# A change to a kernel

A Trainium2 kernel in Tile for eight cores. Each change is traced through the code before it is run; then its result is given, and at the end why.

## The inputs

From the reference program:

~~~python
D_MODEL = 1024
BATCH = 1
SEQ = 512
DEPTH = 1
N_META = 16
CONV_DIM = 512
CONV_WIDTH = 31
RET_HEADS = 4
RET_DK = 128
RET_DV = 256
RET_CHUNK = 128
ROPE_BASE = 10000.0
PEER_HEADS = 8
PEER_NKEYS = 128
PEER_NEXPERTS = PEER_NKEYS * PEER_NKEYS
PEER_DKEY = 256
PEER_TOPK = 16
PEER_BLOCK = 256
EPS = 1e-6
QK_W = RET_HEADS * RET_DK
V_W = RET_HEADS * RET_DV
IN_COLS = 2 * CONV_DIM + 2 * QK_W + 2 * V_W + 2 * D_MODEL
SPLIT_POINTS = (
    CONV_DIM,
    2 * CONV_DIM,
    2 * CONV_DIM + QK_W,
    2 * CONV_DIM + 2 * QK_W,
    2 * CONV_DIM + 2 * QK_W + V_W,
    2 * CONV_DIM + 2 * QK_W + 2 * V_W,
    2 * CONV_DIM + 2 * QK_W + 2 * V_W + D_MODEL,
)
kernel_name = "hybrid_conv_retention_peer_block"
_drawn_inputs = setup_float32
def setup_float32(seed: int = 0) -> dict:
    key = jax.random.key(0)
    ks = jax.random.split(key, 20)
    f32 = jnp.float32
    nrm = lambda k, shape, s: jax.random.normal(k, shape, f32) * s
    return {
        "x": nrm(ks[0], (BATCH, SEQ, D_MODEL), 1.0),
        "meta_tokens": nrm(ks[1], (N_META, D_MODEL), 1.0),
        "norm_mix_g": 1.0 + nrm(ks[2], (DEPTH, D_MODEL), 0.01),
        "w_in": nrm(ks[3], (DEPTH, D_MODEL, IN_COLS), D_MODEL ** -0.5),
        "conv_dw_w": nrm(ks[4], (DEPTH, CONV_WIDTH, CONV_DIM), CONV_WIDTH ** -0.5),
        "conv_dw_b": nrm(ks[5], (DEPTH, CONV_DIM), 0.01),
        "conv_ln_g": 1.0 + nrm(ks[6], (DEPTH, CONV_DIM), 0.01),
        "conv_ln_b": nrm(ks[7], (DEPTH, CONV_DIM), 0.01),
        "conv_proj_w": nrm(ks[8], (DEPTH, CONV_DIM, D_MODEL), CONV_DIM ** -0.5),
        "ret_proj_w": nrm(ks[9], (DEPTH, V_W, D_MODEL), V_W ** -0.5),
        "w_out": nrm(ks[10], (DEPTH, D_MODEL, D_MODEL), D_MODEL ** -0.5),
        "norm_ffn_g": 1.0 + nrm(ks[11], (DEPTH, D_MODEL), 0.01),
        "peer_w_q": nrm(ks[12], (DEPTH, D_MODEL, PEER_HEADS * PEER_DKEY), D_MODEL ** -0.5),
        "peer_sub_keys": nrm(ks[13], (DEPTH, PEER_HEADS, 2, PEER_NKEYS, PEER_DKEY // 2), (PEER_DKEY // 2) ** -0.5),
        "peer_u": nrm(ks[14], (DEPTH, PEER_NEXPERTS, D_MODEL), D_MODEL ** -0.5),
        "peer_v": nrm(ks[15], (DEPTH, PEER_NEXPERTS, D_MODEL), 0.5),
        "norm_final_g": 1.0 + nrm(ks[16], (D_MODEL,), 0.01),
    }
def setup_float32(seed=0):
    import zlib
    import numpy as np
    out = dict(_drawn_inputs(seed))
    spreads = {}
    factors = {'conv_dw_b': 7.789,
     'conv_ln_g': 53.616,
     'conv_ln_b': 56.031,
     'norm_final_g': 187.903,
     'norm_mix_g': 8.53,
     'norm_ffn_g': 21.161}
    for name, (base, spread) in spreads.items():
        noise = np.random.default_rng([zlib.crc32(name.encode()), seed]).standard_normal(out[name].shape)
        drawn = base * np.exp(spread * noise) if base else spread * noise
        out[name] = __import__('jax').numpy.asarray(drawn.astype(out[name].dtype))
    for name, factor in factors.items():
        out[name] = (out[name] * factor).astype(out[name].dtype)
    return out
def setup_inputs():
    return {k: jnp.asarray(v).astype(jnp.bfloat16) for k, v in setup_float32(0).items()}
~~~

## The kernel

This version passes the check below. Parts that the changes do not touch are left out, as marked.

~~~python
import numpy as np
import ml_dtypes
from concourse import bass, mybir
F32 = mybir.dt.float32
F16 = mybir.dt.float16
BF = mybir.dt.bfloat16
U16 = mybir.dt.uint16
AF = mybir.ActivationFunctionType
OP = mybir.AluOpType
AX = mybir.AxisListType
EIGHT = ("core_a", "core_b", "hbm")
G8 = [list(range(8))]
EPS = 1e-6
NEG = -3.0e38
ET = mybir.EngineType
BLOCKS = [(0, 1, 16), (1, 2, 8), (2, 4, 5), (4, 8, 3), (8, 16, 1)]
NC_ = sum((b - a) * n for a, b, n in BLOCKS)
def input_shard_spec():
    return {
        "conv_dw_w": (None, None, EIGHT),
        "conv_dw_b": (None, EIGHT),
        "peer_w_q": (None, None, EIGHT),
        "peer_sub_keys": (None, EIGHT, None, None, None),
        "peer_u": (None, EIGHT, None),
        "peer_v": (None, EIGHT, None),
    }
def _consts():
    half = 64
    freqs = (10000.0 ** (-np.arange(half, dtype=np.float32) / half)).astype(np.float32)
    ang = np.arange(528, dtype=np.float32)[None, :] * np.concatenate([freqs, freqs])[:, None]
    cos, sin = np.cos(ang), np.sin(ang)
    sin[:64] *= -1.0
    iota = np.tile(np.arange(128, dtype=np.float32), (128, 1))
    ident = np.eye(128, dtype=np.float32)
    perm = np.roll(np.eye(128, dtype=np.float32), 64, axis=1)
    idst = np.tile(np.eye(64, dtype=np.float32), (2, 1))
    sel = np.zeros((128, 3, 240), np.float32)
    for q in range(3):
        for k in range(16):
            sel[q * 16 + k, q, 112 + k] = 1.0
    ca = np.concatenate([cos, sin, perm, idst], axis=1).astype(np.float16)
    cb = np.concatenate([iota, sel.reshape(128, 720)], axis=1).astype(np.float16)
    p, f = np.arange(128)[:, None], np.arange(528)[None, :]
    ms = []
    for h in range(4):
        lg = np.log(1.0 - 2.0 ** (-5.0 - h))
        ms.append(np.where(f >= p, np.exp(lg * np.maximum(f - p, 0)), 0.0) * 128 ** -0.5)
    return ca, cb, np.concatenate(ms, 0).astype(ml_dtypes.bfloat16), ident
def kernel(tc, ins, outs):
    nc = tc.nc
    out = outs[0]
    V, S, P, T, SY = nc.vector, nc.scalar, nc.gpsimd, nc.tensor, nc.sync
    x, meta = ins["x"], ins["meta_tokens"]
    ca_np, cb_np, ms_np, id_np = _consts()
    ca_d = nc.inline_tensor(ca_np, "ca")
    cb_d = nc.inline_tensor(cb_np, "cb")
    ms_d = nc.inline_tensor(ms_np, "retmask")
    idb_d = nc.inline_tensor(id_np.astype(ml_dtypes.bfloat16), "identb")
    idh_d = nc.inline_tensor(id_np.astype(np.float16), "identh")
    with tc.sbuf_pool(name="sb", bufs=1) as sb, tc.psum_pool(name="ps", bufs=8) as pp:
        def bank(shape, dt=F32, name="bank"):
            return pp.tile(shape, dt, name=name, tag="bank")
        def t2k(shape, dt, name):
            return sb.tile(shape, dt, name=name, tag="t2", bufs=5)
        def t1k(shape, dt, name):
            return sb.tile(shape, dt, name=name, tag="t1", bufs=8)
        turn = [0]
        sent = []
        NOSYNC = mybir.DependencyInfo(mybir.DependencyClass.NoSync, mybir.DependencyReason.DATA)
        def xchg(dst, src, **kw):
            red = "reduce" in kw
            turn[0] += 1
            with tc.collective(replica_groups=G8, shared_outs=[dst], shared_ins=[src] if red else [], sems=1, stream=turn[0] % 4) as cc:
                (recv,) = cc.sems
                n = cc.remote_dma_broadcast_einops(dst, src, remote_sem=recv, **kw)
                if sent:
                    tc.add_manual_dep(cc.last_trigger.ins, sent[-1].ins.name, NOSYNC, reason="send in turn")
                sent.append(cc.last_trigger)
                cc.wait_inc(recv, n, acquire=[dst], acquire_for_writing=[src] if red else [])
        pid = SY.partition_id()
        SYNC = mybir.DependencyInfo(mybir.DependencyClass.Sync, mybir.DependencyReason.DATA)
        def after(a, b):
            tc.add_manual_dep(a.ins, b.ins.name, SYNC, reason="pace the loads")
        paced = []
        def pload(dst, src, gate=None, ahead=3):
            d = SY.dma_start(out=dst, in_=src)
            if gate is not None:
                after(d, gate)
            if len(paced) >= ahead:
                after(d, paced[-ahead])
            paced.append(d)
        man = tc.manual_schedule(engines={ET.PE, ET.SP, ET.Activation, ET.DVE})
        man.__enter__()
        eps = sb.tile([128, 1], F32, name="eps")
        V.memset(eps[:], EPS)
        junk = sb.tile([128, 1], F32, name="junk")
        def table(f):
            S.activation(junk[:], eps[:], f)
        table(AF.Sqrt)
        wrm = sb.tile([128, 512], BF, name="wrm", tag="t1", bufs=8)
        V.memset(wrm[:], 0.0)
        def warm(n):
            pw = bank([128, 512])
            for _ in range(n):
                T.matmul(pw[:], lhsT=wrm[:, 0:128], rhs=wrm[:], start=True, stop=True)
        xall = sb.tile([128, 5, 1024], BF, name="xall", tag="T16a")
        xsq = sb.tile([128, 5, 1024], BF, name="xsq", tag="T16b")
        XO = [1, 2, 3, 4, 0]
        for i in XO:
            n = 16 if i == 0 else 128
            SY.dma_start(out=xall[:n, i, :], in_=meta[:, :] if i == 0 else x[0, (i - 1) * 128 : i * 128, :])
        idh = sb.tile([128, 128], F16, name="idh")
        S.dma_start(out=idh[:], in_=idh_d[:, :])
        idb = sb.tile([128, 128], BF, name="idb")
        S.dma_start(out=idb[:], in_=idb_d[:, :])
        ca = sb.tile([128, ca_np.shape[1]], F16, name="ca")
        cosT, sinT, perm, idst = [ca[:, a:b] for a, b in ((0, 528), (528, 1056), (1056, 1184), (1184, 1248))]
        cb = sb.tile([128, cb_np.shape[1]], F16, name="cb")
        iota = cb[:, 0:128]
        sel = cb[0:48, 128:848].rearrange("p (q c) -> p q c", q=3)
        mhalf = sb.tile([128, 1], F32, name="mhalf")
        V.memset(mhalf[:], -0.5)
        vr1 = sb.tile([8, 128], BF, name="vr1")
        S.dma_start(out=vr1[:], in_=ins["norm_mix_g"][0, :].rearrange("(k p) -> k p", p=128))
        cwr = sb.tile([16, 128], BF, name="cwr")
        V.memset(cwr[:], 0.0)
        cw = ins["conv_dw_w"][0]
        P.dma_start(out=cwr[:, 0:64], in_=cw[0:31:2, :])
        P.dma_start(out=cwr[0:15, 64:128], in_=cw[1:31:2, :])
        vr64 = sb.tile([17, 64], BF, name="vr64")
        P.dma_start(out=vr64[0:8], in_=ins["conv_ln_g"][0, :].rearrange("(k p) -> k p", p=64))
        P.dma_start(out=vr64[8:16], in_=ins["conv_ln_b"][0, :].rearrange("(k p) -> k p", p=64))
        P.dma_start(out=vr64[16:17], in_=ins["conv_dw_b"][0, :].rearrange("(k p) -> k p", p=64))
        vr2 = sb.tile([16, 128], BF, name="vr2")
        P.dma_start(out=vr2[0:8], in_=ins["norm_ffn_g"][0, :].rearrange("(k p) -> k p", p=128))
        P.dma_start(out=vr2[8:16], in_=ins["norm_final_g"][:].rearrange("(k p) -> k p", p=128))
        def vflip(src, k, p, name, dt=BF):
            t = sb.tile([p, k], dt, name=name)
            pt = bank([p, k], BF)
            T.transpose(pt[:], src, idb[:k, :k])
            V.tensor_copy(t[:], pt[:])
            return t
        def ones(k, m, v, dt, name):
            t = sb.tile([k, m], dt, name=name)
            V.memset(t[:], v)
            return t
        o512h = ones(64, 64, 1.0 / 512, F16, "o512h")
        o512c = ones(64, 1, 1.0 / 512, BF, "o512c")
        o1c = ones(128, 1, 1.0, BF, "o1c")
        o1f = ones(64, 128, 1.0, F32, "o1f")
        o1b = ones(128, 128, 1.0, BF, "o1b")
        eps64 = ones(128, 1, EPS / 64, F32, "eps64")
        hp = sb.tile([128, 544], F16, name="hp")
        V.memset(hp[:], 0.0)
        def isqrt(dst, src, scale, bias):
            S.activation(dst, src, AF.Sqrt, scale=scale, bias=bias)
            V.reciprocal(dst, dst)
        w_in = ins["w_in"][0].rearrange("(k p) n -> p k n", p=128)
        wg = sb.tile([128, 8, 896], BF, name="wg", tag="T16d")
        cols = [
# ... lines 161 to 168 left out
        uT = sb.tile([128, 8, 16, 128], BF, name="uT")
        ud = ins["peer_u"][0].rearrange("(a p) d -> p a d", p=128)
        urs = {}
        def uload(a, gate=None):
            if a % 4 == 0:
                big = a == 8
                urs[a // 4] = sb.tile([128, 4, 1024], BF, name="ur", tag="T16d" if big else "E8", bufs=1 if big else 2)
            pload(urs[a // 4][:, a % 4, :], ud[:, a, :], gate=gate)
        done = [0]
        def utrans():
            a = done[0]
            done[0] += 1
            pt = bank([128, 8, 128], BF)
            for k in range(8):
                T.transpose(pt[:, k, :], urs[a // 4][:, a % 4, k * 128 : (k + 1) * 128], idb[:])
            return a, pt
        def uevac(a, pt, e=None):
            (e or (V.tensor_copy if a % 2 == 0 else S.copy))(uT[:, :, a, :], pt[:])
        def ufill(n, e=None):
            for _ in range(n):
                uevac(*utrans(), e)
        for j, (o, sl, n) in enumerate(cols):
            SY.dma_start(out=wg[:, :, o : o + n], in_=w_in[:, :, sl])
            if j == 3:
                SY.dma_start(out=ca[:], in_=ca_d[:, :])
        rmask = sb.tile([128, 528], BF, name="rmask")
        SY.dma_start(out=rmask[:], in_=ms_d[bass.ds((pid // 2) * 128, 128), :])
        xo = t2k([64, 1024], BF, "xo")
        SY.dma_start(out=xo[:], in_=x[0, bass.ds(pid * 64, 64), :])
        kr = t2k([128, 2, 128], BF, "kr")
        SY.dma_start(out=kr[:], in_=ins["peer_sub_keys"][0, 0].rearrange("q k d -> k q d"))
        xnT = sb.tile([128, 8, 528], F16, name="xnT", tag="X8", bufs=1)
        rss = {}
        def xstat(i):
            n = 16 if i == 0 else 128
            ss = sb.tile([128, 1], F32, name="ss", tag="ss", bufs=5)
            if i == 1:
                V.scalar_tensor_tensor(xsq[:n, i, :], xall[:n, i, :], 1.0, xall[:n, i, :], OP.mult, OP.mult, accum_out=ss[:n])
            else:
                S.activation(xsq[:n, i, :], xall[:n, i, :], AF.Square, accum_out=ss[:n])
            rs = sb.tile([128, 1], F32, name="rs", tag="rs", bufs=5)
            S.activation(rs[:n], ss[:n], AF.Sqrt, scale=1.0 / 1024, bias=eps[:n])
            rss[i] = rs
        for i in XO[:4]:
            xstat(i)
        drs = {}
        def xdiag(i):
            n = 16 if i == 0 else 128
            drs[i] = sb.tile([128, 128], F16, name="dr", tag="dr", bufs=3)
            V.reciprocal(rss[i][:n], rss[i][:n])
            (V if i in (1, 2) else P).tensor_scalar(drs[i][:n, :n], idh[:n, :n], rss[i][:n], None, OP.mult)
        def xmm(i):
            n = 16 if i == 0 else 128
            pts = [bank([128, 4, 128]) for _ in range(2)]
            for kk in range(8):
                T.matmul(pts[kk // 4][:, kk % 4, :n], lhsT=xall[:n, i, kk * 128 : (kk + 1) * 128], rhs=drs[i][:n, :n], start=True, stop=True)
            return pts
        def xev(i, pts, hf):
            n = 16 if i == 0 else 128
            o = 0 if i == 0 else 16 + (i - 1) * 128
            pt = pts[hf]
            if i in (3, 4) and hf == 1:
                for k in range(4):
                    kk = 4 * hf + k
                    S.activation(xnT[:, kk, o : o + n], pt[:, k, :n], AF.Copy, scale=g1f[:, kk : kk + 1])
            else:
                V.tensor_tensor(xnT[:, 4 * hf : 4 * hf + 4, o : o + n], pt[:, :, :n], g1T[:, 4 * hf : 4 * hf + 4].unsqueeze(2).to_broadcast([128, 4, n]), OP.mult)
        warm(9)
        xdiag(XO[0])
        g1T = vflip(vr1[:], 8, 128, "g1T")
        g1f = sb.tile([128, 8], F32, name="g1f")
        V.tensor_copy(g1f[:], g1T[:])
        zka = []
        def zk_half(h):
            if h == 0:
                zka.append(bank([128, 512]))
            for k in range(8):
                T.matmul(zka[0][:, 256 * h : 256 * h + 256], lhsT=wg[:, k, 256:384], rhs=xnT[:, k, 16 + 256 * h : 272 + 256 * h], start=(k == 0), stop=(k == 7))
        x1 = xmm(1)
        warm(2)
        xdiag(2)
        x2 = xmm(2)
        warm(1)
        xev(1, x1, 0)
        xev(1, x1, 1)
        xdiag(3)
        x3 = xmm(3)
        warm(1)
        xev(2, x2, 0)
        xev(2, x2, 1)
        xdiag(4)
        x4 = xmm(4)
        zk_half(0)
        xev(3, x3, 0)
        xev(3, x3, 1)
        xev(4, x4, 0)
        xev(4, x4, 1)
        dg = t2k([128, 16, 64], F16, "dg")
        cbf = sb.tile([64, 1], F32, name="cbf")
        cp = sb.tile([64, 8, 1024], BF, name="cp", tag="T16a")
        cpd = ins["conv_proj_w"][0].rearrange("(r p) n -> p r n", p=64)
        rp = sb.tile([128, 8, 1024], BF, name="rp", tag="T16b")
        rpd = ins["ret_proj_w"][0].rearrange("(r p) n -> p r n", p=128)
        wo = sb.tile([128, 8, 1024], BF, name="wo", tag="T16c")
        wod = ins["w_out"][0].rearrange("(r p) n -> p r n", p=128)
        wq = sb.tile([128, 8, 256], BF, name="wq")
        wqd = ins["peer_w_q"][0].rearrange("(k p) n -> p k n", p=128)
        for c in range(4):
            pload(rp[:, 2 * c : 2 * c + 2, :], rpd[:, 2 * c : 2 * c + 2, :])
# ... lines 278 to 286 left out
        kT = sb.tile([128, 2, 128], BF, name="kT")
        xoT = sb.tile([128, 8, 64], BF, name="xoT")
        def zT(o, lo=16, hi=528, mid=None):
            a = bank([128, hi - lo])
            for k in range(8):
                T.matmul(a[:], lhsT=wg[:, k, o : o + 128], rhs=xnT[:, k, lo:hi], start=(k == 0), stop=(k == 7))
                if k == 3 and mid is not None:
                    mid()
            return a
        def rot(zz):
            dst = t1k([128, 528], F16, "rotd")
            t1 = t1k([128, 528], F16, "rtmp1")
            t2 = t1k([128, 528], F16, "rtmp2")
            def piece(a, b):
                V.tensor_tensor(t2[:, a:b], zz[:, a:b], cosT[:, a:b], OP.mult)
                sw = bank([128, 512])
                T.matmul(sw[:, : b - a], lhsT=perm, rhs=zz[:, a:b], start=True, stop=True)
                V.tensor_tensor(t1[:, a:b], sw[:, : b - a], sinT[:, a:b], OP.mult)
                V.tensor_tensor(dst[:, a:b], t1[:, a:b], t2[:, a:b], OP.add)
            return dst, piece
        xstat(XO[4])
        zk_half(1)
        zk = t1k([128, 528], F16, "zz")
        S.copy(zk[:, 16:528], zka[0][:])
        table(AF.Tanh)
        wT = vflip(cwr[:], 16, 128, "wT")
        v64 = vflip(vr64[:], 17, 64, "v64")
        lgT, lbT = v64[:, 0:8], v64[:, 8:16]
        V.tensor_copy(cbf[:], v64[:, 16:17])
        v2 = vflip(vr2[:], 16, 128, "v2")
        g2T, gfT = v2[:, 0:8], v2[:, 8:16]
        xdiag(0)
        V.scalar_tensor_tensor(dg[:], idst.unsqueeze(1).to_broadcast([128, 16, 64]), 0.5, wT[:].unsqueeze(2).to_broadcast([128, 16, 64]), OP.mult, OP.mult)
        za = zT(0)
        tb = t1k([64, 528], F16, "tb")
        S.activation(tb[:, 16:528], za[64:128, :], AF.Tanh, scale=0.5)
        x0 = xmm(0)
        kr_, krot = rot(zk)
        krot(16, 528)
        xev(0, x0, 0)
        xev(0, x0, 1)
        zqp = zT(128)
        zkb = zT(256, 0, 16)
        zb = zT(0, 0, 16)
        zq = t1k([128, 528], F16, "zz")
        S.copy(zq[:, 16:528], zqp[:])
        S.copy(zk[:, 0:16], zkb[:])
        S.activation(tb[:, 0:16], zb[64:128, :], AF.Tanh, scale=0.5)
        V.scalar_tensor_tensor(hp[0:64, 30:542], tb[:, 16:528], 1.0, za[0:64, :], OP.add, OP.mult)
        jt = [(0, 16)] + [(16 + 128 * m, 128) for m in range(4)]
        vv = sb.tile([128, 5, 128], BF, name="vv")
        def vproj(i):
            j0, n = jt[i]
            pv = bank([128, 128])
            for k in range(8):
                T.matmul(pv[:n, :], lhsT=xnT[:, k, j0 : j0 + n], rhs=wg[:, k, 384:512], start=(k == 0), stop=(k == 7))
            S.copy(vv[:n, i, :], pv[:n, :])
        vproj(0)
        vproj(1)
        qr_, qrot = rot(zq)
        qrot(16, 528)
        krot(0, 16)
        V.scalar_tensor_tensor(hp[0:64, 14:30], tb[:, 0:16], 1.0, zb[0:64, :], OP.add, OP.mult)
        for i in range(2, 5):
            vproj(i)
        sc = sb.tile([128, 5, 512], BF, name="sc", tag="E5", bufs=1)
        for i in (1, 2, 3, 4, 0):
            j0, n = jt[i]
            lo = 0 if i == 0 else 128 * (i - 1)
            w = 512 - lo
            ps = bank([128, 512])
            T.matmul(ps[:n, :w], lhsT=kr_[:, j0 : j0 + n], rhs=qr_[:, 16 + lo : 528], start=True, stop=True)
            mk = rmask[:n, 16:528] if i == 0 else rmask[:, 0:w]
            V.tensor_tensor(sc[:n, i, :w], ps[:n, :w], mk, OP.mult)
            if i == 1:
                V.tensor_copy(hp[64:128, 13:541], hp[0:64, 14:542])
        e8 = lambda ap: ap.rearrange("p (s t) -> p s t", s=8)
        pc = bank([64, 512])
        for j in range(16):
            T.matmul(pc[:], lhsT=dg[:, j, :], rhs=hp[:, 2 * j : 2 * j + 512], start=(j == 0), stop=(j == 15))
        cvs = t1k([64, 512], F16, "cvs")
        S.activation(cvs[:], pc[:], AF.Identity, bias=cbf[:])
        cvr = t1k([64, 8, 64], F16, "cvr")
        xchg(cvr[:], cvs[:], rearrange="R p (S t) -> S p R t", sizes={"S": 8})
        po = bank([128, 512])
        for i, (j0, n) in enumerate(jt):
            lo = 0 if i == 0 else 128 * (i - 1)
            w = 512 - lo
            T.matmul(po[:, lo:512], lhsT=vv[:n, i, :], rhs=sc[:n, i, :w], start=(i == 0), stop=(i == 4))
        os_ = t1k([128, 512], BF, "os")
        S.copy(os_[:], po[:])
        orc = t1k([128, 8, 64], BF, "orc")
        xchg(orc[:], os_[:], rearrange="R p (S t) -> S p R t", sizes={"S": 8})
        ga = zT(512)
        gs = t1k([128, 512], F16, "gs")
        S.activation(gs[:], ga[:], AF.Tanh, scale=0.5)
        sgg = t1k([128, 8, 64], BF, "sgg")
        pm = bank([64, 64])
        for r in range(8):
            T.matmul(pm[:], lhsT=o512h[:], rhs=cvr[:, r, :], start=(r == 0), stop=(r == 7))
        mean = sb.tile([64, 64], F16, name="mean")
        V.tensor_copy(mean[:], pm[:])
        xc = t1k([64, 8, 64], F16, "xc")
        bc64 = lambda ap: ap.unsqueeze(1).to_broadcast([64, 8, 64])
        V.tensor_tensor(xc[:], cvr[:], bc64(mean[:]), OP.subtract)
        V.scalar_tensor_tensor(sgg[:], e8(gs[:]), 1.0, e8(ga[:]), OP.add, OP.mult)
        grc = t1k([128, 8, 64], BF, "grc")
        xchg(grc[:], sgg[:], rearrange="R p S t -> S p R t")
        sq = t1k([64, 8, 64], BF, "sq")
        S.activation(sq[:], xc[:], AF.Square)
        xg = t2k([64, 8, 64], F32, "xg")
        V.tensor_tensor(xg[:], xc[:], lgT.unsqueeze(2).to_broadcast([64, 8, 64]), OP.mult)
        sqo = t1k([128, 8, 64], BF, "sqo")
        S.activation(sqo[:], orc[:], AF.Square)
        snd = t2k([128, 8, 2, 64], F16, "snd")
        rv = sb.tile([64, 1], F32, name="rv")
        r4 = sb.tile([64, 4], F32, name="r4")
        dv = sb.tile([64, 64], F32, name="dv")
        d4 = sb.tile([64, 4, 64], F32, name="d4", tag="t1", bufs=8)
        rso = bank([128, 4, 64])
        def lnvar():
            pv_ = bank([64, 1])
            for r in range(8):
                T.matmul(pv_[:], lhsT=sq[:, r, :], rhs=o512c[:], start=(r == 0), stop=(r == 7))
            V.tensor_scalar(rv[:], pv_[:], EPS, None, OP.add)
            P.tensor_tensor(rv[:], rv[:], mhalf[:64], OP.pow)
            V.tensor_scalar(dv[:], idh[:64, :64], rv[:], None, OP.mult)
        def rsob():
            V.tensor_tensor(d4[:], idh[:64, :64].unsqueeze(1).to_broadcast([64, 4, 64]), r4[:].unsqueeze(2).to_broadcast([64, 4, 64]), OP.mult)
            T.matmul(rso[:], lhsT=o1f[:], rhs=d4[:], start=True, stop=True)
        def gate(hf, mid):
            a = zT(640 + 128 * hf, mid=mid)
            S.activation(snd[:, :, hf, :], e8(a[:]), AF.Tanh, scale=0.5)
        gate(0, lnvar)
        pbc = bank([64, 64])
        T.matmul(pbc[:], lhsT=o1f[:, :64], rhs=dv[:], start=True, stop=True)
        pm2 = bank([64, 4])
        for h in range(4):
            for q in range(2):
                T.matmul(pm2[:, h : h + 1], lhsT=sqo[:, 2 * h + q, :], rhs=o1c[:], start=(q == 0), stop=(q == 1))
        V.tensor_scalar(r4[:], pm2[:], 1.0 / 64, 4 * EPS, OP.mult, OP.add)
        P.tensor_tensor(r4[:], r4[:], mhalf[:64].to_broadcast([64, 4]), OP.pow)
        V.tensor_tensor(xg[:], xg[:], bc64(pbc[:]), OP.mult)
        xl = t1k([64, 8, 64], F16, "xl")
        V.tensor_tensor(xl[:], xg[:], lbT.unsqueeze(2).to_broadcast([64, 8, 64]), OP.add)
        th_ = t1k([64, 8, 64], F16, "th_")
        S.activation(th_[:], xl[:], AF.Tanh, scale=0.5)
        gate(1, None)
        rsob()
        rcv = sb.tile([128, 8, 2, 64], F16, name="rcv")
        xchg(rcv[:], snd[:], rearrange="R p S q t -> S p R q t")
        og = t2k([128, 8, 64], F32, "og")
        V.tensor_tensor(og[:], orc[:], grc[:], OP.mult)
        q4 = lambda ap: ap.rearrange("p (h q) t -> p h q t", q=2)
        oa = t1k([128, 8, 64], F16, "oa")
        V.tensor_tensor(q4(oa[:]), q4(og[:]), rso[:].unsqueeze(2).to_broadcast([128, 4, 2, 64]), OP.mult)
        cva = t1k([64, 8, 64], F16, "cva")
        V.scalar_tensor_tensor(cva[:], th_[:], 1.0, xl[:], OP.add, OP.mult)
        table(AF.Sqrt)
        for a in range(8, 12):
            uload(a)
        pt = bank([128, 2, 128], BF)
        for j in range(2):
            T.transpose(pt[:, j, :], kr[:, j, :], idb[:])
        S.copy(kT[:], pt[:])
        pt = bank([128, 8, 64], BF)
        for k in range(8):
            T.transpose(pt[:, k, :], xo[:, k * 128 : (k + 1) * 128], idb[:64, :64])
        S.copy(xoT[:], pt[:])
        m1 = t2k([128, 8, 64], F32, "m1")
        m2 = t2k([128, 8, 64], F32, "m2")
        mg = t1k([128, 8, 64], F16, "mg")
        as8 = lambda ap: ap.rearrange("p (r q) t -> p r q t", q=2)
        prt = bank([128, 8, 64])
        def rproj(m0, m1_):
            for m in range(m0, m1_):
                for r in range(8):
                    T.matmul(prt[:, m, :], lhsT=rp[:, r, m * 128 : (m + 1) * 128], rhs=oa[:, r, :], start=(r == 0), stop=(r == 7))
        rproj(0, 8)
        V.scalar_tensor_tensor(as8(m2[:]), rcv[:, 4:8], 1.0, as8(prt[:]), OP.add, OP.mult)
        pcv = [bank([128, 4, 64]) for _ in range(2)]
        for m in range(8):
            for r in range(8):
                T.matmul(pcv[m // 4][:, m % 4, :], lhsT=cp[:, r, m * 128 : (m + 1) * 128], rhs=cva[:, r, :], start=(r == 0), stop=(r == 7))
        for hf in range(2):
            sl = slice(4 * hf, 4 * hf + 4)
            V.scalar_tensor_tensor(as8(m1[:, sl]), rcv[:, 2 * hf : 2 + 2 * hf], 1.0, as8(pcv[hf][:]), OP.add, OP.mult)
            V.scalar_tensor_tensor(mg[:, sl], m1[:, sl], 0.5, m2[:, sl], OP.mult, OP.add)
        h2 = sb.tile([128, 8, 64], F32, name="h2")
        hg = t1k([128, 8, 64], F16, "hg")
        s2 = t1k([128, 8, 64], BF, "s2")
        xa = sb.tile([128, 8, 8, 64], F16, name="xa", tag="X8", bufs=1)
        ufill(2, S.copy)
        phs = [bank([128, 4, 64]) for _ in range(2)]
        for m in range(8):
            for r in range(8):
                T.matmul(phs[m // 4][:, m % 4, :], lhsT=wo[:, r, m * 128 : (m + 1) * 128], rhs=mg[:, r, :], start=(r == 0), stop=(r == 7))
        for hf in range(2):
            sl = slice(4 * hf, 4 * hf + 4)
            V.scalar_tensor_tensor(h2[:, sl], phs[hf][:], 0.5, xoT[:, sl], OP.mult, OP.add)
            V.scalar_tensor_tensor(hg[:, sl], h2[:, sl], 0.125, g2T[:, sl].unsqueeze(2).to_broadcast([128, 4, 64]), OP.mult, OP.mult)
            S.activation(s2[:, sl], h2[:, sl], AF.Square)
            xchg(xa[:, :, sl, :], hg[:, sl], repeat="R p m t -> S p R m t")
        ufill(1, V.tensor_copy)
# ... lines 491 to 493 left out
        r2 = sb.tile([128, 64], F32, name="r2")
        S.activation(r2[:], pr2[:], AF.Sqrt, scale=1.0 / 65536, bias=eps64[:])
        r2h = sb.tile([128, 64], F16, name="r2h")
        V.reciprocal(r2[:], r2[:])
        V.tensor_copy(r2h[:], r2[:])
        r2b = t1k([128, 8, 64], F16, "r2b")
        xchg(r2b[:], r2h[:], repeat="R p t -> S p R t")
        table(AF.Gelu_apprx_tanh)
        ufill(11 - done[0])
        for a in range(12, 16):
            uload(a, sent[-1])
        pload(cb[:], cb_d[:, :])
        vt = sb.tile([128, 16, 1024], BF, name="vt")
        vd = ins["peer_v"][0].rearrange("(a p) d -> p a d", p=128)
        for a in range(8):
            pload(vt[:, 2 * a : 2 * a + 2, :], vd[:, 2 * a : 2 * a + 2, :], gate=None)
        qT = sb.tile([128, 2, 4, 8, 16], F16, name="qT", tag="t2", bufs=5)
        for p in range(2):
            pq = bank([128, 8, 64])
            for k in range(8):
                T.matmul(pq[:], lhsT=wq[:, k, p * 128 : (p + 1) * 128], rhs=xa[:, :, k, :], start=(k == 0), stop=(k == 7))
            for k in range(4) if p else ():
                V.tensor_tensor(xa[:, :, k, :], xa[:, :, k, :], r2b[:], OP.mult)
            grj = lambda ap: ap.rearrange("p r (g j) -> p r g j", g=4)
            V.tensor_tensor(qT[:, p].rearrange("p g r j -> p r g j"), grj(pq[:]), grj(r2b[:]), OP.mult)
        for k in range(4, 8):
            V.tensor_tensor(xa[:, :, k, :], xa[:, :, k, :], r2b[:], OP.mult)
        ufill(1, S.copy)
        ss_ = sb.tile([128, 4, 2, 128], F32, name="skeys", tag="E5", bufs=1)
        for g in range(4):
            pS = bank([128, 2, 128])
            for p in range(2):
                T.matmul(pS[:, p, :], lhsT=qT[:, p, g].rearrange("p r j -> p (r j)"), rhs=kT[:, p, :], start=True, stop=True)
            S.copy(ss_[:, g], pS[:])
        ufill(2, S.copy)
        pe = sb.tile([128, 16, 8, 64], F16, name="pe", tag="T16c")
        an = [0]
        def act(n):
            for _ in range(n):
                a = an[0]
                an[0] += 1
                pa = bank([128, 8, 64])
                for k in range(8):
                    T.matmul(pa[:], lhsT=uT[:, k, a, :], rhs=xa[:, :, k, :], start=(k == 0), stop=(k == 7))
                S.activation(pe[:, a], pa[:], AF.Gelu_apprx_tanh)
                if done[0] < 16:
                    ufill(1, S.copy)
        def tk(shape, dt, name, bufs=2):
            return sb.tile(shape, dt, name=name, tag="tk_" + name, bufs=bufs)
        iota54 = iota[:, 0:NC_]
        t16s, idxs, c16s, eids, mks, vals = {}, {}, {}, {}, {}, {}
        def top16(vals_, idx_, srcs, tmp):
            n = range(len(srcs))
            for j in n:
                V.max(vals_[j][:, 0:8], srcs[j])
            for j in n:
                V.max_index(idx_[j][:, 0:8], vals_[j][:, 0:8], srcs[j])
            for j in n:
                V.match_replace(tmp[j], vals_[j][:, 0:8], srcs[j], NEG)
            for j in n:
                V.max(vals_[j][:, 8:16], tmp[j])
            for j in n:
                V.max_index(idx_[j][:, 8:16], vals_[j][:, 8:16], tmp[j])
        scr = sb.tile([128, 4096], F32, name="scr", tag="T16b")
        GP = [(j, p) for j in range(2) for p in range(2)]
        def keymax(th):
# ... lines 560 to 565 left out
            ia = tk([128, 2, 16], F32, "ia")
            P.tensor_scalar(ia[:], idx[:, :, 0, :], 128.0, None, OP.mult)
            eid = scr[:, 3072 + 256 * th : 3072 + 256 * th + 2 * NC_].rearrange("p (j n) -> p j n", j=2)
            o = 0
            for a, b, n in BLOCKS:
                r = b - a
                sh = [128, 2, r, n]
                P.tensor_tensor(eid[:, :, o : o + r * n].rearrange("p j (r n) -> p j r n", r=r), ia[:, :, a:b].unsqueeze(3).to_broadcast(sh), idx[:, :, 1, 0:n].unsqueeze(2).to_broadcast(sh), OP.add)
                o += r * n
            t16s[th], eids[th] = t16, eid
        def candmax(th):
# ... lines 577 to 579 left out
            for a, b, n in BLOCKS:
                r = b - a
                sh = [128, 2, r, n]
                V.tensor_tensor(cand[:, :, o : o + r * n].rearrange("p j (r n) -> p j r n", r=r), t16[:, :, 0, a:b].unsqueeze(3).to_broadcast(sh), t16[:, :, 1, 0:n].unsqueeze(2).to_broadcast(sh), OP.add)
                o += r * n
            c16 = tk([128, 2, 16], F32, "c16")
# ... lines 586 to 589 left out
            pf = tk([128, 32, 2], F16, "pf")
            V.tensor_copy(pf[:], p16[:].rearrange("p j k -> p (j k)").unsqueeze(2).to_broadcast([128, 32, 2]))
            mk = tk([128, 32, NC_], F16, "mk", 1)
            h = NC_ // 2
            v4 = lambda ap: ap.rearrange("p k (i j) -> p k i j", j=2)
            V.tensor_tensor(v4(mk[:]), v4(iota54.unsqueeze(1).to_broadcast([128, 32, NC_])), pf[:].unsqueeze(2).to_broadcast([128, 32, h, 2]), OP.is_equal)
            mk2 = scr[:, 0 : 32 * NC_].rearrange("p (j k n) -> p j k n", j=2, k=16)
            for j in range(2):
                P.tensor_tensor(mk2[:, j], mk[:, 16 * j : 16 * j + 16, :], eids[th][:, j].unsqueeze(1).to_broadcast([128, 16, NC_]), OP.mult)
            mks[th] = mk2
        exs = {}
        def expo(th):
            c16 = c16s[th]
            ng = tk([128, 2], F32, "ng")
            V.tensor_scalar(ng[:], c16[:, :, 0], -1.0, None, OP.mult)
            ex = tk([128, 2, 16], F32, "ex")
            zs = tk([128, 2], F32, "zs")
            for j in range(2):
                S.activation(ex[:, j], c16[:, j], AF.Exp, bias=ng[:, j : j + 1], accum_out=zs[:, j : j + 1])
            exs[th] = (ex, zs)
        def decode(th):
# ... lines 611 to 623 left out
        wrb = sb.tile([128, 2, 8, 16, 32], F16, name="wrb", tag="T16a")
        def sendhk(th):
            pt = bank([48, 2, 128], F16)
            hv = tk([48, 8, 32], F16, "hv")
            for j in range(2):
                T.transpose(pt[:, j, :], vals[th][:, j].rearrange("p q k -> p (q k)"), idh[:])
            V.tensor_copy(hv[:].rearrange("p s (j t) -> p s j t", j=2), pt[:].rearrange("p j (s t) -> p s j t", s=8))
            hr = tk([48, 8, 32], F16, "hr")
            xchg(hr[:], hv[:], rearrange="R p S t -> S p R t")
            hrs[th] = hr
        def spread(th):
            hk = bank([128, 3, 32])
            for q in range(3):
                for h in range(8):
                    T.matmul(hk[:, q, :], lhsT=sel[:, q, 112 - 16 * h : 240 - 16 * h], rhs=hrs[th][:, h, :], start=(h == 0), stop=(h == 7))
            h_ = tk([128, 3, 32, 2], F16, "hsd")
            V.tensor_copy(h_[:], hk[:].unsqueeze(3).to_broadcast([128, 3, 32, 2]))
            hsd[th] = h_
        def hot(th, t0, t1, stages=(0, 1, 2)):
            sh = [128, 16, 64, 2]
            if 0 in stages:
                ABs[th, t0] = sb.tile([128, 2, 16, 128], F16, name="AB", tag="E8", bufs=2)
# ... lines 646 to 648 left out
            A, B = v(ABs[th, t0][:, 0]), v(ABs[th, t0][:, 1])
# ... lines 650 to 657 left out
        def wmm(th, b0, b1):
            if b0 == 0:
                wss[th] = sb.tile([128, 8, 16, 32], F16, name="ws", tag="T16d")
# ... lines 661 to 670 left out
        def pmul(th, a0, a1):
            sl = pe[:, a0:a1, :, 32 * th : 32 * th + 32]
            V.tensor_tensor(sl, sl, wr[th][:, :, a0:a1, :].rearrange("p r a t -> p a r t"), OP.mult)
# ... lines 674 to 707 left out
        GR = [(0, 32), (32, 16), (48, 16)]
        ts = lambda g: slice(GR[g][0], GR[g][0] + GR[g][1])
        rrs, prs, pys, yas = {}, {}, {}, {}
        def vcols(g, c0, c1, d0, d1):
            n = GR[g][1]
            if d0 == c0:
                prs[g, c0] = sb.tile([128, c1 - c0, 8, n], BF, name="pr", tag="t2", bufs=5)
# ... lines 715 to 719 left out
            if d1 == c1:
# ... lines 721 to 729 left out
                else:
                    rr = sb.tile([128, c1 - c0, n], BF, name="rr", tag="rr", bufs=5)
                    xchg(rr[:], prs[g, c0][:], reduce="R p m S t -> S p m t", op=OP.add)
                    rrs[g, c0] = rr[:]
        def addres(g, c0, c1):
            V.tensor_tensor(h3[:, c0:c1, ts(g)], h2[:, c0:c1, ts(g)], rrs[g, c0], OP.add)
            S.activation(s3[:, c0:c1, ts(g)], h3[:, c0:c1, ts(g)], AF.Square)
            V.tensor_tensor(hq[:, c0:c1, ts(g)], h3[:, c0:c1, ts(g)], gfT[:, c0:c1].unsqueeze(2).to_broadcast([128, c1 - c0, GR[g][1]]), OP.mult)
        def fold(g, c0, c1):
            n = GR[g][1]
            if c0 == 0:
                pys[g] = [bank([n, 4, 128], BF), bank([n, 4, 128], BF), bank([n, 1])]
            for m in range(c0, c1):
                T.matmul(pys[g][2][:], lhsT=s3[:, m, ts(g)], rhs=o1c[:], start=(m == 0), stop=(m == 7))
                T.transpose(pys[g][m // 4][:, m % 4, :], hq[:, m, ts(g)], idb[:])
        def finish(g):
            t0, n = GR[g]
            r3 = tk([32, 1], F32, "r3")
            isqrt(r3[:n], pys[g][2][:], 1.0 / 1024, eps[:n])
            yo = sb.tile([n, 8, 128], BF, name="yo", tag="t2", bufs=5)
            V.tensor_scalar(yo[:, 0:4], pys[g][0][:], r3[:n], None, OP.mult)
            S.activation(yo[:, 4:8], pys[g][1][:], AF.Copy, scale=r3[:n])
            ya = sb.tile([n, 8, 1024], BF, name="ya", tag="T16a" if g == 1 else "T16b")
            xchg(ya[:], yo[:].rearrange("p m d -> p (m d)"), repeat="R p d -> S p R d")
            yas[g] = ya[:]
            if g != 1:
                SY.dma_start(out=out[0].rearrange("(r t) d -> t r d", t=64)[t0 : t0 + n], in_=ya[:])
# ... lines 757 to 789 left out
~~~

## The check

Each version is built for the chip and then run in the instruction-level simulator with its race detector on. The run must end, and the outputs must be finite and agree with the reference within bounds. A version can fail by a data race, a semaphore race, a deadlock, NaN or inf, wrong values, a read of memory that it has not written, or a refusal by the build. The simulator fills memory that was never written with NaN and refuses most reads of bytes that still belong to an earlier tile. Tile gives a tile its slot at its first write; tiles of one tag take their slots in the order in which the code first writes them, while other ready work may be reordered; a deadlock over slots is found when the kernel is built.

## Change 1, to the kernel above

~~~diff
--- before.py
+++ after.py
@@ -106,13 +106,15 @@
         xall = sb.tile([128, 5, 1024], BF, name="xall", tag="T16a")
         xsq = sb.tile([128, 5, 1024], BF, name="xsq", tag="T16b")
         XO = [1, 2, 3, 4, 0]
+        vr1 = sb.tile([8, 128], BF, name="vr1")
+        SY.dma_start(out=vr1[:], in_=ins["norm_mix_g"][0, :].rearrange("(k p) -> k p", p=128))
         for i in XO:
             n = 16 if i == 0 else 128
             SY.dma_start(out=xall[:n, i, :], in_=meta[:, :] if i == 0 else x[0, (i - 1) * 128 : i * 128, :])
+        idb = sb.tile([128, 128], BF, name="idb")
+        S.dma_start(out=idb[:], in_=idb_d[:, :])
         idh = sb.tile([128, 128], F16, name="idh")
         S.dma_start(out=idh[:], in_=idh_d[:, :])
-        idb = sb.tile([128, 128], BF, name="idb")
-        S.dma_start(out=idb[:], in_=idb_d[:, :])
         ca = sb.tile([128, ca_np.shape[1]], F16, name="ca")
         cosT, sinT, perm, idst = [ca[:, a:b] for a, b in ((0, 528), (528, 1056), (1056, 1184), (1184, 1248))]
         cb = sb.tile([128, cb_np.shape[1]], F16, name="cb")
@@ -120,8 +122,6 @@
         sel = cb[0:48, 128:848].rearrange("p (q c) -> p q c", q=3)
         mhalf = sb.tile([128, 1], F32, name="mhalf")
         V.memset(mhalf[:], -0.5)
-        vr1 = sb.tile([8, 128], BF, name="vr1")
-        S.dma_start(out=vr1[:], in_=ins["norm_mix_g"][0, :].rearrange("(k p) -> k p", p=128))
         cwr = sb.tile([16, 128], BF, name="cwr")
         V.memset(cwr[:], 0.0)
         cw = ins["conv_dw_w"][0]
@@ -198,46 +198,27 @@
         kr = t2k([128, 2, 128], BF, "kr")
         SY.dma_start(out=kr[:], in_=ins["peer_sub_keys"][0, 0].rearrange("q k d -> k q d"))
         xnT = sb.tile([128, 8, 528], F16, name="xnT", tag="X8", bufs=1)
-        rss = {}
-        def xstat(i):
+        ss5 = sb.tile([128, 5], F32, name="ss5")
+        V.memset(ss5[:], 1.0)
+        for i in XO:
             n = 16 if i == 0 else 128
-            ss = sb.tile([128, 1], F32, name="ss", tag="ss", bufs=5)
-            if i == 1:
-                V.scalar_tensor_tensor(xsq[:n, i, :], xall[:n, i, :], 1.0, xall[:n, i, :], OP.mult, OP.mult, accum_out=ss[:n])
-            else:
-                S.activation(xsq[:n, i, :], xall[:n, i, :], AF.Square, accum_out=ss[:n])
-            rs = sb.tile([128, 1], F32, name="rs", tag="rs", bufs=5)
-            S.activation(rs[:n], ss[:n], AF.Sqrt, scale=1.0 / 1024, bias=eps[:n])
-            rss[i] = rs
-        for i in XO[:4]:
-            xstat(i)
-        drs = {}
-        def xdiag(i):
-            n = 16 if i == 0 else 128
-            drs[i] = sb.tile([128, 128], F16, name="dr", tag="dr", bufs=3)
-            V.reciprocal(rss[i][:n], rss[i][:n])
-            (V if i in (1, 2) else P).tensor_scalar(drs[i][:n, :n], idh[:n, :n], rss[i][:n], None, OP.mult)
+            S.activation(xsq[:n, i, :], xall[:n, i, :], AF.Square, accum_out=ss5[:n, i : i + 1])
+        rs5 = sb.tile([128, 5], F32, name="rs5")
+        S.activation(rs5[:], ss5[:], AF.Sqrt, scale=1.0 / 65536, bias=eps64[:])
+        r16 = t1k([128, 528], F16, "r16")
+        o1h = ones(128, 128, 1.0, F16, "o1h")
         def xmm(i):
             n = 16 if i == 0 else 128
-            pts = [bank([128, 4, 128]) for _ in range(2)]
-            for kk in range(8):
-                T.matmul(pts[kk // 4][:, kk % 4, :n], lhsT=xall[:n, i, kk * 128 : (kk + 1) * 128], rhs=drs[i][:n, :n], start=True, stop=True)
-            return pts
-        def xev(i, pts, hf):
+            pt = bank([128, 8, 128], BF)
+            for k in range(8):
+                T.transpose(pt[:, k, :n], xall[:n, i, k * 128 : (k + 1) * 128], idb[:n, :n])
+            return pt
+        def xev(i, pt):
             n = 16 if i == 0 else 128
             o = 0 if i == 0 else 16 + (i - 1) * 128
-            pt = pts[hf]
-            if i in (3, 4) and hf == 1:
-                for k in range(4):
-                    kk = 4 * hf + k
-                    S.activation(xnT[:, kk, o : o + n], pt[:, k, :n], AF.Copy, scale=g1f[:, kk : kk + 1])
-            else:
-                V.tensor_tensor(xnT[:, 4 * hf : 4 * hf + 4, o : o + n], pt[:, :, :n], g1T[:, 4 * hf : 4 * hf + 4].unsqueeze(2).to_broadcast([128, 4, n]), OP.mult)
-        warm(9)
-        xdiag(XO[0])
+            V.scalar_tensor_tensor(xnT[:, :, o : o + n], pt[:, :, :n], 0.125, g1T[:].unsqueeze(2).to_broadcast([128, 8, n]), OP.mult, OP.mult)
+        warm(5)
         g1T = vflip(vr1[:], 8, 128, "g1T")
-        g1f = sb.tile([128, 8], F32, name="g1f")
-        V.tensor_copy(g1f[:], g1T[:])
         zka = []
         def zk_half(h):
             if h == 0:
@@ -245,24 +226,28 @@
             for k in range(8):
                 T.matmul(zka[0][:, 256 * h : 256 * h + 256], lhsT=wg[:, k, 256:384], rhs=xnT[:, k, 16 + 256 * h : 272 + 256 * h], start=(k == 0), stop=(k == 7))
         x1 = xmm(1)
-        warm(2)
-        xdiag(2)
+        warm(1)
+        xev(1, x1)
         x2 = xmm(2)
         warm(1)
-        xev(1, x1, 0)
-        xev(1, x1, 1)
-        xdiag(3)
+        xev(2, x2)
         x3 = xmm(3)
         warm(1)
-        xev(2, x2, 0)
-        xev(2, x2, 1)
-        xdiag(4)
+        xev(3, x3)
         x4 = xmm(4)
+        x0 = xmm(0)
+        warm(1)
         zk_half(0)
-        xev(3, x3, 0)
-        xev(3, x3, 1)
-        xev(4, x4, 0)
-        xev(4, x4, 1)
+        xev(4, x4)
+        xev(0, x0)
+        V.reciprocal(rs5[:], rs5[:])
+        prr = [bank([128, 512]), bank([128, 16])]
+        def rbc(i):
+            n = 16 if i == 0 else 128
+            dr = sb.tile([128, 128], F16, name="dr", tag="dr", bufs=3)
+            V.tensor_scalar(dr[:n, :n], idh[:n, :n], rs5[:n, i : i + 1], None, OP.mult)
+            dst = prr[1][:] if i == 0 else prr[0][:, (i - 1) * 128 : i * 128]
+            T.matmul(dst, lhsT=o1h[:n, :], rhs=dr[:n, :n], start=True, stop=True)
         dg = t2k([128, 16, 64], F16, "dg")
         cbf = sb.tile([64, 1], F32, name="cbf")
         cp = sb.tile([64, 8, 1024], BF, name="cp", tag="T16a")
@@ -298,41 +283,47 @@
             t1 = t1k([128, 528], F16, "rtmp1")
             t2 = t1k([128, 528], F16, "rtmp2")
             def piece(a, b):
-                V.tensor_tensor(t2[:, a:b], zz[:, a:b], cosT[:, a:b], OP.mult)
+                V.tensor_tensor(t2[:, a:b], zz[:, a:b], cosR[:, a:b], OP.mult)
                 sw = bank([128, 512])
                 T.matmul(sw[:, : b - a], lhsT=perm, rhs=zz[:, a:b], start=True, stop=True)
-                V.tensor_tensor(t1[:, a:b], sw[:, : b - a], sinT[:, a:b], OP.mult)
+                V.tensor_tensor(t1[:, a:b], sw[:, : b - a], sinR[:, a:b], OP.mult)
                 V.tensor_tensor(dst[:, a:b], t1[:, a:b], t2[:, a:b], OP.add)
             return dst, piece
-        xstat(XO[4])
+        table(AF.Tanh)
         zk_half(1)
+        for i in XO:
+            rbc(i)
         zk = t1k([128, 528], F16, "zz")
         S.copy(zk[:, 16:528], zka[0][:])
-        table(AF.Tanh)
+        S.copy(r16[:, 16:528], prr[0][:])
+        S.copy(r16[:, 0:16], prr[1][:])
         wT = vflip(cwr[:], 16, 128, "wT")
         v64 = vflip(vr64[:], 17, 64, "v64")
         lgT, lbT = v64[:, 0:8], v64[:, 8:16]
         V.tensor_copy(cbf[:], v64[:, 16:17])
         v2 = vflip(vr2[:], 16, 128, "v2")
         g2T, gfT = v2[:, 0:8], v2[:, 8:16]
-        xdiag(0)
-        V.scalar_tensor_tensor(dg[:], idst.unsqueeze(1).to_broadcast([128, 16, 64]), 0.5, wT[:].unsqueeze(2).to_broadcast([128, 16, 64]), OP.mult, OP.mult)
+        cosR = t1k([128, 528], F16, "cosR")
+        V.tensor_tensor(cosR[:], cosT, r16[:], OP.mult)
+        sinR = t1k([128, 528], F16, "sinR")
+        V.tensor_tensor(sinR[:], sinT, r16[:], OP.mult)
         za = zT(0)
-        tb = t1k([64, 528], F16, "tb")
-        S.activation(tb[:, 16:528], za[64:128, :], AF.Tanh, scale=0.5)
-        x0 = xmm(0)
         kr_, krot = rot(zk)
         krot(16, 528)
-        xev(0, x0, 0)
-        xev(0, x0, 1)
+        zar = t1k([128, 528], F16, "zar")
+        V.tensor_tensor(zar[:, 16:528], za[:], r16[:, 16:528], OP.mult)
+        tb = t1k([64, 528], F16, "tb")
+        S.activation(tb[:, 16:528], zar[64:128, 16:528], AF.Tanh, scale=0.5)
+        V.scalar_tensor_tensor(dg[:], idst.unsqueeze(1).to_broadcast([128, 16, 64]), 0.5, wT[:].unsqueeze(2).to_broadcast([128, 16, 64]), OP.mult, OP.mult)
         zqp = zT(128)
         zkb = zT(256, 0, 16)
         zb = zT(0, 0, 16)
         zq = t1k([128, 528], F16, "zz")
         S.copy(zq[:, 16:528], zqp[:])
         S.copy(zk[:, 0:16], zkb[:])
-        S.activation(tb[:, 0:16], zb[64:128, :], AF.Tanh, scale=0.5)
-        V.scalar_tensor_tensor(hp[0:64, 30:542], tb[:, 16:528], 1.0, za[0:64, :], OP.add, OP.mult)
+        V.tensor_tensor(zar[:, 0:16], zb[:], r16[:, 0:16], OP.mult)
+        S.activation(tb[:, 0:16], zar[64:128, 0:16], AF.Tanh, scale=0.5)
+        V.scalar_tensor_tensor(hp[0:64, 30:542], tb[:, 16:528], 1.0, zar[0:64, 16:528], OP.add, OP.mult)
         jt = [(0, 16)] + [(16 + 128 * m, 128) for m in range(4)]
         vv = sb.tile([128, 5, 128], BF, name="vv")
         def vproj(i):
@@ -340,13 +331,13 @@
             pv = bank([128, 128])
             for k in range(8):
                 T.matmul(pv[:n, :], lhsT=xnT[:, k, j0 : j0 + n], rhs=wg[:, k, 384:512], start=(k == 0), stop=(k == 7))
-            S.copy(vv[:n, i, :], pv[:n, :])
+            S.activation(vv[:n, i, :], pv[:n, :], AF.Copy, scale=rs5[:n, i : i + 1])
         vproj(0)
         vproj(1)
         qr_, qrot = rot(zq)
         qrot(16, 528)
         krot(0, 16)
-        V.scalar_tensor_tensor(hp[0:64, 14:30], tb[:, 0:16], 1.0, zb[0:64, :], OP.add, OP.mult)
+        V.scalar_tensor_tensor(hp[0:64, 14:30], tb[:, 0:16], 1.0, zar[0:64, 0:16], OP.add, OP.mult)
         for i in range(2, 5):
             vproj(i)
         sc = sb.tile([128, 5, 512], BF, name="sc", tag="E5", bufs=1)
@@ -379,7 +370,9 @@
         xchg(orc[:], os_[:], rearrange="R p (S t) -> S p R t", sizes={"S": 8})
         ga = zT(512)
         gs = t1k([128, 512], F16, "gs")
-        S.activation(gs[:], ga[:], AF.Tanh, scale=0.5)
+        gar = t1k([128, 512], F16, "gar")
+        V.tensor_tensor(gar[:], ga[:], r16[:, 16:528], OP.mult)
+        S.activation(gs[:], gar[:], AF.Tanh, scale=0.5)
         sgg = t1k([128, 8, 64], BF, "sgg")
         pm = bank([64, 64])
         for r in range(8):
@@ -389,7 +382,7 @@
         xc = t1k([64, 8, 64], F16, "xc")
         bc64 = lambda ap: ap.unsqueeze(1).to_broadcast([64, 8, 64])
         V.tensor_tensor(xc[:], cvr[:], bc64(mean[:]), OP.subtract)
-        V.scalar_tensor_tensor(sgg[:], e8(gs[:]), 1.0, e8(ga[:]), OP.add, OP.mult)
+        V.scalar_tensor_tensor(sgg[:], e8(gs[:]), 1.0, e8(gar[:]), OP.add, OP.mult)
         grc = t1k([128, 8, 64], BF, "grc")
         xchg(grc[:], sgg[:], rearrange="R p S t -> S p R t")
         sq = t1k([64, 8, 64], BF, "sq")
@@ -416,7 +409,9 @@
             T.matmul(rso[:], lhsT=o1f[:], rhs=d4[:], start=True, stop=True)
         def gate(hf, mid):
             a = zT(640 + 128 * hf, mid=mid)
-            S.activation(snd[:, :, hf, :], e8(a[:]), AF.Tanh, scale=0.5)
+            zg = t1k([128, 512], F16, "zg")
+            V.tensor_tensor(zg[:], a[:], r16[:, 16:528], OP.mult)
+            S.activation(snd[:, :, hf, :], e8(zg[:]), AF.Tanh, scale=0.5)
         gate(0, lnvar)
         pbc = bank([64, 64])
         T.matmul(pbc[:], lhsT=o1f[:, :64], rhs=dv[:], start=True, stop=True)
~~~

### Trace

1. The hunks, in the diff's order.
 - Loads: `vr1` moves from the Act queue to SP, ahead of the `xall` loads; `idb` is loaded before `idh`.
 - Statistics: `xstat`, `xdiag` and the tags `ss` and `rs` go. `ss5`, `rs5` ([128, 5] F32), `r16` (tag `t1`) and `o1h` arrive.
 - `xmm` becomes eight transposes into one BF bank, and `xev` becomes one DVE op scaled by 0.125. `g1f` goes.
 - `zk_half(0)`, `xev(4, x4)` and `xev(0, x0)` are reordered. `prr` (two banks) and `rbc` (tag `dr`) arrive.
 - `rot` reads `cosR` and `sinR`, both new in tag `t1`. `zar` (tag `t1`) takes the place of `za` and `zb` in the glu. `table(AF.Tanh)` moves earlier.
 - `vproj` evacuates with a scale from `rs5`. `gar` and `zg` (tag `t1`) precede the gate activations.

2. Loads. `vr1` is written by its SP DMA before `vflip(vr1[:], 8, 128, "g1T")` reads it. `idb` and `idh` are each still written once, before use. Closed.

3. Statistics: is any part of `ss5` read unwritten? `V.memset(ss5[:], 1.0)` covers all 128 rows of 5 columns. The Square ops then overwrite `ss5[:n, i : i + 1]`, where i = 0 fills only rows 0–15. The Sqrt reads all of it, so rows 16–127 of column 0 hold 1.0 and stay finite. `eps64` is written by `ones(128, 1, EPS / 64, F32, "eps64")`, above this point. The value is sqrt(ss/65536 + EPS/64) = rms/8, and its reciprocal is 8/rms. With `xnT` = x·g/8, the product is x·g/rms, as before. Closed on values.

4. Transposes: does the bank hold them? [128, 8, 128] BF is 8·128·2 = 2048 bytes, one 2 KiB bank. Each transpose writes n = 128 or 16 contiguous 2-byte elements, an even run starting at k·256 bytes. The Trainium skill's PSUM page says that such aligned pairs land at their own addresses. `xev` takes one PSUM input (`pt`) and one SBUF input (`g1T`), which is legal for VectorE. Closed.

5. `prr`: four matmuls with `start=True` write columns 0–127, 128–255, 256–383 and 384–511 of one bank. A later start clears written bits but not data, and no region is accumulated into a second time. Each `dr` is diagonal and `o1h[:n, :]` is all ones, so every output row carries 8/rms per token. `r16[:, 16:528]` comes from `prr[0]` and `r16[:, 0:16]` from `prr[1]`, so all 528 columns are written before `cosR`. Closed.

6. `vproj` scale: `jt[0] = (0, 16)` is meta, and `rs5` column 0 is meta. `jt[i]` starts at 16 + 128(i−1), matching column i. `V.reciprocal(rs5[:], rs5[:])` comes earlier in the code. Closed.

7. Tag `t1`: `t1k` still has `bufs=8`, and it gains `r16`, `cosR`, `sinR`, `zar`, `gar` and `zg`. Do eight slots suffice? First the old load. At the second rotation it held zk, tb, rtmp2(k), rtmp1(k), kr_, zq, rtmp2(q) and rtmp1(q), which is 8. `qr_` is first written after the last reads of `zq` (the `t2` product and the perm matmul), so it could take that slot. The old code therefore used every slot, with `wrm` already released after its last `warm`.

8. Now the new first writes, in code order.
 - `wrm` is written at the top; its last printed reader is `warm(1)` after `x0 = xmm(0)`, so its slot comes back.
 - Slot 1: zk, by `S.copy(zk[:, 16:528], zka[0][:])`.
 - Slot 2: r16, by `S.copy(r16[:, 16:528], prr[0][:])`.
 - Slots 3 and 4: cosR and sinR.
 - Slots 5, 6 and 7: rtmp2, rtmp1 and rotd (`kr_`), in `krot(16, 528)`.
 - Slot 8: zar, by `V.tensor_tensor(zar[:, 16:528], za[:], r16[:, 16:528], OP.mult)`.
 - Ninth: tb, by `S.activation(tb[:, 16:528], zar[64:128, 16:528], AF.Tanh, scale=0.5)`.

9. Can any of the eight be released before that ninth write? Each one's remaining accesses:
 - zk: `S.copy(zk[:, 0:16], zkb[:])` and `krot(0, 16)`, both later.
 - cosR and sinR: `qrot(16, 528)` and `krot(0, 16)`, both later.
 - rtmp2, rtmp1 and kr_: `krot(0, 16)` writes their columns 0–15 through the same tiles; `kr_` is also read by the score matmuls.
 - r16: `V.tensor_tensor(zar[:, 0:16], zb[:], r16[:, 0:16], OP.mult)`, then `gar` and `zg`.
 - zar: the write of columns 0–15, the second Tanh, and both `hp` ops, the first of which reads `tb` itself.
 None is finished. All eight slots are held when `tb` needs one.

10. Could other work overtake and free one? `man = tc.manual_schedule(engines={ET.PE, ET.SP, ET.Activation, ET.DVE})` keeps the Act stream in code order, and the tag's first writes follow code order too. With the Tanh into `tb` blocked, the later Act copies `zq[:, 16:528]` and `zk[:, 0:16]` do not issue. `krot(0, 16)` reads `zk[:, 0:16]`, so it never runs, which keeps zk, cosR, sinR, rtmp2, rtmp1 and kr_ held. `zar` needs the `hp` op that reads `tb`. `r16` needs gate work much further down, behind the stalled streams. Every release lies behind the write that waits for it: a closed cycle over slots.

11. Do the left-out lines matter here? Lines 278–286 lie between the `rp` loads and `kT`, before these writes, and could only add holders. The helper `t1k` is printed with `bufs=8`, and the diff does not alter it. Nothing unseen loosens the cycle.

12. Remaining places. `dr` with `bufs=3` is released by each `rbc` matmul in turn. In PSUM, `zka` and `prr` are evacuated by the Act copies before the `vflip` outputs matter. In SBUF, `o1h` adds 256 bytes per partition, while `ss`, `rs` and `g1f` leave. `gar` and `zg` add further `t1` demand, but the stall comes before them.

13. Weighing: values, operand rules and initialisation all close. The slot cycle at the first write of `tb` is certain on every schedule, since nine simultaneously live tiles meet eight slots under fixed engine order. It should be found when the kernel is built, as a deadlock over tag `t1`.

Verdict before the run: it deadlocks (chance of passing: 3 in 100).

### Result

The version deadlocked.

~~~text
concourse.bass_interp.DeadlockException: Deadlock detected!
Tile tb_360 (needed by I-361, InstActivation from kernel.py::316) is waiting for a slot of tag 't1' of pool 'sb' (bufs=8); all of that tag's slots are held by cosR_337, r16_178, rotd_350, rtmp1_351, rtmp2_352, sinR_339, zar_358, zz_320.
Tile ur_632 (needed by I-633, InstDMACopy from kernel.py::86) is waiting for a slot of tag 'T16d' of pool 'sb' (bufs=1); all of that tag's slots are held by wg_152.
If the tiles on a line above must be live at the same time, raise bufs= for their tag or give some of them another tag.
Core 0, ins I-391, InstTensorCopy from kernel.py::322 deadlocked waiting for instruction I-361, InstActivation from kernel.py::316 to start in instruction I-391
Core 0, ins I-392, InstTensorCopy from kernel.py::323 deadlocked waiting for instruction I-391, InstTensorCopy from kernel.py::322 to start in instruction I-392
Core 0, ins I-394, InstActivation from kernel.py::325 deadlocked waiting for instruction I-392, InstTensorCopy from kernel.py::323 to start in instruction I-394
Core 0, ins I-395, InstTensorScalarPtr from kernel.py::326 deadlocked waiting for instruction I-361, InstActivation from kernel.py::316 to complete in instruction I-395
Core 0, ins I-406, InstActivation from kernel.py::334 deadlocked waiting for instruction I-394, InstActivation from kernel.py::325 to start in instruction I-406
Core 0, ins I-416, InstActivation from kernel.py::334 deadlocked waiting for instruction I-406, InstActivation from kernel.py::334 to start in instruction I-416
Core 0, ins I-420, InstTensorTensor from kernel.py::286 deadlocked waiting for instruction I-391, InstTensorCopy from kernel.py::322 to complete in instruction I-420
Core 0, ins I-420, InstTensorTensor from kernel.py::286 deadlocked waiting for instruction I-395, InstTensorScalarPtr from kernel.py::326 to start in instruction I-420
[cut]
~~~

## Trying a fix

Steps 8 to 10 found this. The message names `tb_360` waiting on `t1` (bufs=8) and lists zz, r16, cosR, sinR, rtmp2, rtmp1, rotd and zar. The `ur_632` line follows, since `wg` is read by later gates. A repair must lower the live count through `qrot` too, without more SBUF.

~~~diff
--- before.py
+++ after.py
@@ -304,8 +304,7 @@
         v2 = vflip(vr2[:], 16, 128, "v2")
         g2T, gfT = v2[:, 0:8], v2[:, 8:16]
-        cosR = t1k([128, 528], F16, "cosR")
-        V.tensor_tensor(cosR[:], cosT, r16[:], OP.mult)
-        sinR = t1k([128, 528], F16, "sinR")
-        V.tensor_tensor(sinR[:], sinT, r16[:], OP.mult)
+        cosR, sinR = cosT, sinT
+        V.tensor_tensor(cosR, cosT, r16[:], OP.mult)
+        V.tensor_tensor(sinR, sinT, r16[:], OP.mult)
         za = zT(0)
         kr_, krot = rot(zk)
@@ -335,8 +334,8 @@
         vproj(0)
         vproj(1)
+        krot(0, 16)
+        V.scalar_tensor_tensor(hp[0:64, 14:30], tb[:, 0:16], 1.0, zar[0:64, 0:16], OP.add, OP.mult)
         qr_, qrot = rot(zq)
         qrot(16, 528)
-        krot(0, 16)
-        V.scalar_tensor_tensor(hp[0:64, 14:30], tb[:, 0:16], 1.0, zar[0:64, 0:16], OP.add, OP.mult)
         for i in range(2, 5):
             vproj(i)
~~~

Scaling the tables in place inside `ca` frees two slots: tb is the seventh tile and zq the eighth. Finishing `krot(0, 16)` and the second `hp` product before `qrot` releases zk, both k temporaries, tb and zar, so the q rotation peaks at five. Later, with r16 held, the necessary live count stays at seven or less. The residual risks are an unseen reader of `cosT` or `sinT`, the already tight SBUF total, and the numerical bounds; none looks large. Chance of passing: 86 in 100.

The patched version passed the check.

The run confirms that the order over tag `t1` now builds and that the outputs pass; the patched version was not run on a chip. The patch cures the fault for the check. No run tested either hunk alone, but by count `rtmp2` of the q rotation would be a ninth tile without the move. It gives up the unscaled tables and the order in which the q rotation came before the k rotation's columns 0–15.

## Why change 1 failed

The rule that decides the case comes from the check's description and the message: a tile waits at its first write for a free slot of its tag, and the build refuses a schedule in which no holder's release can come first.

Before the change, `tb` was written second in this stretch, ahead of the k rotation, and the rotations read `cosT` and `sinT` inside `ca`. The peak of eight was reached in the q rotation and fitted `bufs=8`; its `rotd` could take the slot of `zq`.

On a chip. The build stops while the instructions are being ordered, so no program exists and nothing reaches a chip.

On a chip. The build stops while the instructions are being ordered, so no program exists and nothing reaches a chip.

The trace in hindsight. The trace's forecast was right. Steps 8 to 10 decided it, and they hold. Step 7's old peak of eight recounts correctly. Step 11 rested on left-out lines, arguing they "could only add holders"; the holder list settles it, since no tile from an unseen line is in it. Step 10 took fixed Act order from `manual_schedule`; the message confirms it. The failing version never reached the values closed in steps 3 to 6; the patched version ran with them and its outputs stayed within bounds.

To carry over. When a change adds tiles to a tag with fixed `bufs`, list that tag's tiles in order of first write and ask, at each write past the count, whether some holder's last use can finish without waiting for that write. Under a manual schedule, whatever comes later in the fixed order of the same engine waits for it. Moving a first write later, as with `tb`, counts as such a change.
